# A change to a kernel

A Trainium2 kernel in raw Bass for eight cores. Each change is traced through the code before it is run; then its result is given, and at the end why.

## The inputs

From the reference program:

~~~python
D_MODEL = 1024
BATCH = 8
SEQ = 2048
DEPTH = 4
DEC_BATCH = 128
DEC_SEQ = 1
PAST_LEN = 16384
PAGE_SIZE = 128
CONV_WIDTH = D_MODEL // 2
CONV_HEADS = 8
CONV_K = 3
SSM_WIDTH = D_MODEL // 2
SSM_GROUP = 16
SSM_GROUPS = SSM_WIDTH // SSM_GROUP
SSM_STATE = 64
_FF_RAW = (8 * D_MODEL + 2) // 3
D_FF = ((_FF_RAW + 255) // 256) * 256
N_IN = 3 * CONV_WIDTH + SSM_WIDTH + 2 * D_MODEL
RMS_EPS = 1e-6
DT_MIN = 1e-3
DT_MAX = 1e-1
kernel_name = "gated_conv_s5_hybrid_step"
def setup_inputs(seed: int = 0) -> dict:
    key = jax.random.key(seed)
    ks = jax.random.split(key, 32)
    f32 = jnp.float32
    nrm = lambda k, s, sc: jax.random.normal(k, s, f32) * sc
    lam_im_base = jnp.pi * jnp.arange(SSM_STATE, dtype=f32)
    return {
        "x_prompt": nrm(ks[0], (BATCH, SEQ, D_MODEL), 1.0),
        "x_sample": nrm(ks[1], (DEC_BATCH, DEC_SEQ, D_MODEL), 1.0),
        "state_conv": nrm(ks[2], (DEPTH, DEC_BATCH, CONV_K - 1, CONV_WIDTH), 1.0),
        "state_ssm_re": nrm(ks[3], (DEPTH, DEC_BATCH, SSM_GROUPS, SSM_STATE), 0.5),
        "state_ssm_im": nrm(ks[4], (DEPTH, DEC_BATCH, SSM_GROUPS, SSM_STATE), 0.5),
        "norm1_g": 1.0 + nrm(ks[5], (DEPTH, D_MODEL), 0.02),
        "w_in": nrm(ks[6], (DEPTH, D_MODEL, N_IN), D_MODEL ** -0.5),
        "conv_w": nrm(ks[7], (DEPTH, CONV_K, CONV_WIDTH), CONV_K ** -0.5),
        "conv_b": nrm(ks[8], (DEPTH, CONV_WIDTH), 0.01),
        "ssm_lam_re": -0.5 + nrm(ks[9], (DEPTH, SSM_GROUPS, SSM_STATE), 0.01),
        "ssm_lam_im": lam_im_base + nrm(ks[10], (DEPTH, SSM_GROUPS, SSM_STATE), 0.01),
        "ssm_log_dt": jax.random.uniform(ks[11], (DEPTH, SSM_GROUPS), f32,
                                         math.log(DT_MIN), math.log(DT_MAX)),
        "ssm_b_re": nrm(ks[12], (DEPTH, SSM_GROUPS, SSM_STATE, SSM_GROUP), (2 * SSM_GROUP) ** -0.5),
        "ssm_b_im": nrm(ks[13], (DEPTH, SSM_GROUPS, SSM_STATE, SSM_GROUP), (2 * SSM_GROUP) ** -0.5),
        "ssm_c_re": nrm(ks[14], (DEPTH, SSM_GROUPS, SSM_GROUP, SSM_STATE), SSM_STATE ** -0.5),
        "ssm_c_im": nrm(ks[15], (DEPTH, SSM_GROUPS, SSM_GROUP, SSM_STATE), SSM_STATE ** -0.5),
        "ssm_d": nrm(ks[16], (DEPTH, SSM_WIDTH), 1.0),
        "w_glu": nrm(ks[17], (DEPTH, SSM_WIDTH, SSM_WIDTH), SSM_WIDTH ** -0.5),
        "b_glu": nrm(ks[18], (DEPTH, SSM_WIDTH), 0.01),
        "w_branch": nrm(ks[19], (DEPTH, CONV_WIDTH + SSM_WIDTH, D_MODEL), (D_MODEL // 2) ** -0.5),
        "w_out": nrm(ks[20], (DEPTH, D_MODEL, D_MODEL), (2 * DEPTH * D_MODEL) ** -0.5),
        "norm2_g": 1.0 + nrm(ks[21], (DEPTH, D_MODEL), 0.02),
        "w_gate_up": nrm(ks[22], (DEPTH, D_MODEL, 2 * D_FF), D_MODEL ** -0.5),
        "w_down": nrm(ks[23], (DEPTH, D_FF, D_MODEL), (2 * DEPTH * D_FF) ** -0.5),
        "final_g": 1.0 + nrm(ks[24], (D_MODEL,), 0.02),
    }
~~~

## The kernel

This version passes the check below. Parts that the changes do not touch are left out, as marked.

~~~python
import math
from contextlib import ExitStack
import numpy as np
import concourse.bass as bass
import concourse.mybir as mybir
from concourse.bass_utils import run_bass_kernel_spmd
F32 = mybir.dt.float32
BF16 = mybir.dt.bfloat16
ALU = mybir.AluOpType
AF = mybir.ActivationFunctionType
D = 1024
DEPTH = 4
NS = 16
# ... lines 14 to 16 left out
NCOL = 1040
# ... lines 18 to 20 left out
PTB = {"n1": 0, "n2": 32, "fg": 64, "cw": 72, "cb": 120, "bg": 136, "d": 152}
# ... lines 22 to 29 left out
def unit_table():
    u = []
    def win(tag, *c):
        u.append((tag, "w_in", 0, 8, list(c)))
    for f0 in range(2):
# ... lines 35 to 42 stand in the diff
    for j in range(8):
        if j % 2 == 0:
            u.append(("wb", "w_branch", 0, 8, [(128 * j, 256)]))
# ... lines 46 to 49 left out
    for (t0, nt) in FFN_PASSES:
# ... lines 51 to 57 left out
ULEN = [kt * sum(n for _, n in cols) for (_, _, _, kt, cols) in UNITS]
UOFF = [sum(ULEN[:i]) for i in range(NU)]
WLEN = sum(ULEN)
# ... lines 61 to 67 stand in the diff
    def mark(self, kind, *key, by=1):
        self.n[kind] = self.n.get(kind, 0) + by
        self.at[(kind,) + key] = self.n[kind]
        return self.sems[kind], by
# ... lines 72 to 74 left out
    def wait_ge(self, kind, *key):
        if self.counting:
            return
        v = self.counts.at[(kind,) + key]
        if self.seen.get(kind, 0) < v:
            self.seen[kind] = v
            self.eng.wait_ge(self.counts.sems[kind], v)
class Counting:
    def then_inc(self, sem, by):
        return self
    def wait_ge(self, sem, v):
        return self
# ... lines 87 to 92 left out
    def tensor_scalar(self, *a, **k):
        return self
# ... lines 95 to 98 left out
    def tensor_copy(self, *a, **k):
        return self
# ... lines 101 to 108 left out
    def dma_start(self, *a, **k):
        return self
def build():
    nc = bass.Bass("TRN2", target_bir_lowering=False, dynamic_dma_scratch_size=4096)
    def din(name, shape):
        return nc.dram_tensor(name, list(shape), F32, kind="ExternalInput").ap()
    def dout(name, shape):
        return nc.dram_tensor(name, list(shape), F32, kind="ExternalOutput").ap()
# ... lines 117 to 124 left out
    bch_in = din("bch", [DEPTH, 4, 32, 512])
# ... lines 126 to 132 left out
    chd = nc.dram_tensor("chd", [5, DEPTH, 4, 2, 2, 4, 64], F32, kind="Internal").ap()
    es = ExitStack()
    def sb(name, shape, dt=F32):
        return es.enter_context(nc.sbuf_tensor(name, list(shape), dt))
    X = sb("X", [128, 8, NCOL])
    H = sb("H", [128, 8, NCOL], BF16)
# ... lines 139 to 148 stand in the diff
    CAF = sb("CAF", [128, 2, 16, 9, 32], BF16)
    KF = sb("KF", [128, 16, 256], BF16)
    BXB = sb("BXB", [128, 2, 16, 32], BF16)
    PRS = sb("PRS", [128, 5, 512])
    AB = sb("AB", [128, 7, 64])
# ... lines 154 to 163 left out
    SNEW = sb("SNEW", [128, 2, 16, NS])
    SCV = sb("SCV", [128, 2, 4, NS])
    CINS = sb("CINS", [128, 4, NS])
# ... lines 167 to 172 stand in the diff
    sems = {k: es.enter_context(nc.semaphore(f"s_{k}")) for k in KINDS}
    sems.update({k: es.enter_context(nc.semaphore(f"d_{k}")) for k in dma_kinds})
    counts = Counts(sems)
    mark = counts.mark
    state = {"counting": True}
    BANK = {}
    SLOT = {}
    UNIT_END = {}
    def bc(ap, dims, off=0):
        return bass.AP(ap.tensor, ap.offset + off, [list(ap.ap[0])] + [list(x) for x in dims])
    def pcol(name, idx):
        r = PTB[name] + idx
        return PT[:, r:r + 1]
# ... lines 186 to 189 left out
    def has_s(it):
        return it // DEPTH == SAMPLE_HALF
# ... lines 192 to 215 left out
    def tensor(e):
        W = Waits(e, counts, state["counting"])
        rel = {}
        st = {"u": 0, "banks": list(range(8)), "i": 0}
# ... lines 220 to 226 left out
        def unit(tag):
            i = st["u"]
            ui = i % NU
            assert UNITS[ui][0] == tag, (tag, UNITS[ui])
            st["u"] = i + 1
            slot = i % NSLOT
            W.wait_ge(f"w{slot}", i)
            kt = UNITS[ui][3]
            return i, RING[:, slot, 0:ULEN[ui]].rearrange("p (k c) -> p k c", k=kt), kt
# ... lines 236 to 244 left out
        def by_row(outs, n_id, b, c0, n, banks, mid=None):
# ... lines 246 to 259 left out
        def sums(n_id, b, c0, n, bk=None):
            bk = ring() if bk is None else take(bk)
            BANK["sum", n_id, b] = bk
            for kt in range(8):
                W.wait_ge("sq", n_id, b, kt)
                ins = e.matmul(PS[:, bk, 0:n], lhsT=ONESB[:], rhs=H[:, kt, c0:c0 + n], start=kt == 0, stop=kt == 7)
            ins.then_inc(*mark("sum", n_id, b))
            rel[bk] = ("rstd", n_id, b, 0)
        def kf_taps(it, r):
            bk = take(7)
            W.wait_ge("caf", it, 7, 1)
            W.wait_ge("bxb", it, 1)
            for i in range(2):
                q = 2 * r + i
                for ri in range(2):
                    for s4 in range(4):
                        ins = e.matmul(PS[32 * s4:32 * s4 + 32, bk, 256 * i + 32 * s4:256 * i + 256], lhsT=BXB[:, ri, q, :],
                                       rhs=CAF[:, ri, q, 0:8 - s4, :], start=i == 0 and ri == 0, stop=ri == 1,
                                       tile_position=(0, 32 * s4), skip_group_check=True)
            ins.then_inc(*mark("kfp", it, r))
            rel[bk] = ("kfd", it, r)
        H8 = [(k, k) for k in range(8)]
        def state_in(it, f):
# ... lines 283 to 297 left out
        def state_out(it, f):
            hb = f % 2
# ... lines 300 to 319 left out
        def sample_in(it):
            b = ring()
            BANK[it, "sb"] = b
            W.wait_ge("vs", it, 3)
            for q in range(16):
                for ri in range(2):
# ... lines 326 to 332 stand in the diff
                e.matmul(PS[:, 2, NS * q:NS * q + NS], lhsT=KF[:, q, 0:128], rhs=VS[:, q, :], start=q == 0, stop=False, skip_group_check=True)
            W.wait_ge("sstb", it)
            for q in range(16):
# ... lines 336 to 340 left out
        def conv_in(it, w, f, b, c0, n):
            W.wait_ge("h", 2 * it, b, 7)
            proj(w, 0, H, H8, c0, n, ("cin", it, f, b), it, "c", f, b)
            proj(w, 1, H, H8, c0, n, ("vcp", it, f, b), it, "v", f, b)
# ... lines 345 to 357 left out
        def mixer(it, first_sums):
            blks = blocks(it)
            nb = len(blks)
            wz = [unit("zu"), unit("zu")]
            wc = unit("cv")
            st["banks"] = [0, 1, 2, 3]
            for b, (c0, n) in enumerate(blks):
                by_row([(wz[f // 2], f % 2, (it, "u", f, b), ("ut", it, f, b)) for f in range(4)], 2 * it, b, c0, n, (4, 5, 6, 7),
                       first_sums if b == 0 else None)
                conv_in(it, wc, 0, b, c0, n)
# ... lines 368 to 387 stand in the diff
            wg = None
            for i, (j, b) in enumerate(ahead):
                if b == 0:
# ... lines 391 to 432 left out
        def ffn(it):
            blks = blocks(it)
            nb = len(blks)
            n_id = 2 * it + 1
# ... lines 437 to 440 left out
            for pi, (t0, nt) in enumerate(FFN_PASSES):
                k0 = 0
                if pi == 0:
                    ws = [unit("fgu"), unit("fgu")]
                    w2 = unit("fgu")
                    for b, (c0, n) in enumerate(blks):
# ... lines 447 to 454 stand in the diff
                    w = unit("fgu")
                    for b, (c0, n) in enumerate(blks):
                        gu(w, t, b, c0, n)
# ... lines 458 to 479 left out
        for b, (c0, n) in enumerate(blocks(0)):
# ... lines 481 to 483 left out
        for it in range(NIT):
            blks = blocks(it)
            nb = len(blks)
# ... lines 487 to 498 left out
    def scalar(e):
        W = Waits(e, counts, state["counting"])
        rel = {}
        def act(out, in_, func, **kw):
            return e.activation(out=out, in_=in_, func=func, **kw)
# ... lines 504 to 509 left out
        def norm(it, which, n_id, b, c0, n):
# ... lines 511 to 517 left out
            for kt in range(8):
# ... lines 519 to 525 left out
                act(H[:, kt, c0:c0 + n], X[:, kt, c0:c0 + n], AF.Square).then_inc(*mark("sq", n_id, b, kt))
            i = slot(b, ("fgx", it, b, 7) if which == "fg" else ("h", n_id, b, 7), "rstd", n_id, b)
            W.wait_ge("sum", n_id, b)
# ... lines 529 to 558 stand in the diff
            for s4 in range(3):
                h = slice(32 * s4, 32 * s4 + 32)
                act(KF[h, 2 * r:2 * r + 2, 32 * s4 + 32:128], PS[h, 7, :].rearrange("p (q c) -> p q c", q=2)[:, :, 32 * s4 + 32:128],
                    AF.Copy).then_inc(*mark("kfa", it, r, s4))
        def mixer(it):
            half, l = half_of(it)
            blks = blocks(it)
            nb = len(blks)
# ... lines 567 to 569 left out
            def v_copy(f, b, c0, n):
                i = slot(b, ("cin", it, f, b), it, "v", f, b)
                W.wait_ge("proj", it, "v", f, b)
                act(SCR[:, i, 0:n], PS[:, BANK[it, "v", f, b], 0:n], AF.Copy).then_inc(*mark("vcp", it, f, b))
            def taps_begin(f):
                i = 4 + 2 * (f % 2)
                slot(i, ("ya", it, f, nb - 1), it, "acc", f)
                slot(i + 1, ("ya", it, f, nb - 1), it, "acc+", f)
                acc = bass.AP(SCR[:].tensor, SCR[:, i, :].offset, [list(SCR[:].ap[0]), [1, NCOL]])
# ... lines 579 to 585 stand in the diff
                    W.wait_ge("ssm", it, f, "y", rg // 2)
                    for s4 in range(4):
                        src = PS[32 * s4:32 * s4 + 32, 2 + rg // 2, 256 * (rg % 2):256 * (rg % 2) + 256].rearrange("p (h k) -> p h k", h=2)
                        dst = bc(R[32 * rg:32 * rg + 32, YS + f, 128 * s4:128 * s4 + 1], [[512, 2], [1, 128]])
                        act(dst, src, AF.Gelu).then_inc(*mark("ys", it, f, rg, s4))
# ... lines 591 to 598 stand in the diff
                    act(at, PS[:, BANK[it, name, j, b], 0:n], AF.Sigmoid).then_inc(*mark("gate", it, j, b, g))
            for b, (c0, n) in enumerate(blks):
                for f in range(4):
# ... lines 602 to 619 stand in the diff
                if i == nb - 1:
                    gelu(2)
                    if has_s(it):
                        W.wait_ge("ssm", it, "sy")
# ... lines 624 to 637 left out
        def ffn(it):
            blks = blocks(it)
            nb = len(blks)
            st = {"k": 0, "step": 0}
            g = tables(it + 1) if it + 1 < NIT else None
            nxt = next(g) if g is not None else None
            def step():
# ... lines 645 to 649 left out
            def silu(t, b, c0, n):
                i = slot(st["k"] % 5 + 3, ("g", it, t, b), it, "silu", t, b)
                st["k"] += 1
                W.wait_ge("proj", it, "g", t, b)
                act(SCR[:, i, 0:n], PS[:, BANK[it, "g", t, b], 0:n], AF.Silu).then_inc(*mark("silu", it, t, b))
            for pi, (t0, nt) in enumerate(FFN_PASSES):
# ... lines 656 to 663 stand in the diff
                        silu(t, b, c0, n)
                        step()
# ... lines 666 to 687 left out
        for b, (c0, n) in enumerate(blocks(0)):
            norm(0, "n1", 0, b, c0, n)
        for it in range(NIT):
# ... lines 691 to 702 left out
    STEP = {}
    def vector(e):
        W = Waits(e, counts, state["counting"])
        st = {"v": 0}
        def tt(out, a, b, op):
            return e.tensor_tensor(out=out, in0=a, in1=b, op=op)
        def stt(out, a, s, b, op0, op1):
            return e.scalar_tensor_tensor(out=out, in0=a, scalar=s, in1=b, op0=op0, op1=op1)
        def own():
            st["v"] += 1
            return mark("v", st["v"])
        def done():
            W.wait_ge("v", st["v"])
        def norm(it, which, n_id, b, c0, n, kts=range(8)):
            half, l = half_of(it)
            i = SLOT["rstd", n_id, b]
            W.wait_ge("rstd", n_id, b, 1)
            name = {"n1": ("n1", l * 8), "n2": ("n2", l * 8), "fg": ("fg", 0)}[which]
            for kt in kts:
                xb = x_before(it, which, kt, b)
                if xb is not None:
                    W.wait_ge(*xb)
                dst = X if which == "fg" else H
                m = mark("fgx", it, b, kt) if which == "fg" else mark("h", n_id, b, kt)
                stt(dst[:, kt, c0:c0 + n], X[:, kt, c0:c0 + n], pcol(name[0], name[1] + kt), SCR[:, i, 0:n], ALU.mult, ALU.mult).then_inc(*m)
        def add_x(it, what, j, b, c0, n):
            W.wait_ge("proj", it, what, j, b)
            prev = {"wo": ("x", it - 1, "fd1", j, b), "fd0": ("x", it, "wo", j, b), "fd1": ("x", it, "fd0", j, b)}[what]
            if what == "wo" and it % DEPTH == 0:
                x_loaded(W, it // DEPTH, b, c0, n, j)
# ... lines 733 to 749 stand in the diff
            yield
            e.tensor_copy(TW[:, 1, :, 0:1], AB[:, 5, q0:q0 + 16].rearrange("p (q o) -> p q o", o=1)).then_inc(*own())
            done()
            n_ = 1
            tb = PRS[:].rearrange("p a b -> p (a b)")
            while n_ < 128:
# ... lines 756 to 773 left out
                done()
                tt(TW[:, 1, :, n_:2 * n_], z1, z2, ALU.add).then_inc(*(own() if n_ < 64 else mark("tw", it)))
                done()
# ... lines 777 to 847 stand in the diff
            for s4 in range(4):
                h = slice(32 * s4, 32 * s4 + 32)
                m = mark("kfd", it, r) if s4 == 3 else own()
                tt(KF[h, 2 * r:2 * r + 2, 32 * s4:32 * s4 + 32], PS[h, 7, :].rearrange("p (q c) -> p q c", q=2)[:, :, 32 * s4:32 * s4 + 32],
                   PRS[h, 3, :].rearrange("p (q c) -> p q c", q=16)[:, 2 * r:2 * r + 2, :], ALU.add).then_inc(*m)
        def mixer(it):
            half, l = half_of(it)
            blks = blocks(it)
# ... lines 856 to 898 stand in the diff
                W.wait_ge("tap", it, f)
                for b, (c0, n) in enumerate(blks):
                    W.wait_ge("proj", it, "zb", f, b)
                    tt(R[:, YA + f, c0:c0 + n], acc[:, c0:c0 + n], PS[:, BANK[it, "zb", f, b], 0:n], ALU.mult).then_inc(*mark("ya", it, f, b))
            def scan(f):
                hb = f % 2
# ... lines 905 to 923 left out
            def scan_rest(f):
                hb = f % 2
# ... lines 926 to 949 left out
                tt(HC[:, l, 0, qs], o1(v1[:, 0]), o1(v2[:, 0]), ALU.subtract).then_inc(*own())
                tt(HC[:, l, 1, qs], o1(v1[:, 1]), o1(v2[:, 1]), ALU.add).then_inc(*mark("scan", it, f, "end"))
            def sample_ssm():
                ar = bc(AB[:, 0, 16 * l:16 * l + 16], [[1, 16], [0, NS]])
                ai = bc(AB[:, 1, 16 * l:16 * l + 16], [[1, 16], [0, NS]])
                t1 = PRS[:, 0, 0:256].rearrange("p (q t) -> p q t", t=NS)
# ... lines 956 to 973 stand in the diff
                    W.wait_ge("ssm", it - 1, 3, "y", 1)
                for c in range(c0 // 128, min(c0 + n, 1024) // 128):
                    hs, s4 = c // 4, c % 4
                    for rg in range(4):
                        e.tensor_copy(V[32 * s4:32 * s4 + 32].rearrange("p (f r) h k -> p r f h k", f=4)[:, rg, :, hs],
                                      R[32 * rg:32 * rg + 32, UT:UT + 4, 128 * c:128 * c + 128]).then_inc(*mark("vu", it, c, rg))
# ... lines 980 to 983 left out
            def merge(j, b, c0, n):
# ... lines 985 to 991 left out
                tt(R[:, MT[j], c0:c0 + n], ga, gs, ALU.add).then_inc(*mark("m", it, j, b))
            if it:
                W.wait_ge("tap", it - 1, 3)
            for b, (c0, n) in enumerate(blks):
# ... lines 996 to 1016 stand in the diff
            for b, (c0, n) in enumerate(blks):
                for mo in range(4):
# ... lines 1019 to 1026 left out
        def tail(it, what, which, n_it, n_id):
            blks = blocks(it)
            nb = len(blks)
            for b, (c0, n) in enumerate(blks):
# ... lines 1031 to 1035 left out
                else:
                    pc0, pn = blks[b - 1]
                    norm(n_it, which, n_id, b - 1, pc0, pn, range(0, 2))
                    add_x(it, what, TAILJ[2], b, c0, n)
# ... lines 1040 to 1046 stand in the diff
            st["step"] = 0
            g = tables(it + 1) if it + 1 < NIT else None
            def step():
# ... lines 1050 to 1053 left out
            def glu(t, t0, b, c0, n):
                i = SLOT[it, "silu", t, b]
                W.wait_ge("silu", it, t, b)
                W.wait_ge("proj", it, "up", t, b)
                tt(R[:, t - t0, c0:c0 + n], SCR[:, i, 0:n], PS[:, BANK[it, "up", t, b], 0:n], ALU.mult).then_inc(*mark("g", it, t, b))
            for pi, (t0, nt) in enumerate(FFN_PASSES):
# ... lines 1060 to 1067 stand in the diff
                        glu(t, t0, b, c0, n)
                        step()
                if pi == 1 and g is not None:
# ... lines 1071 to 1079 left out
        def parameters():
# ... lines 1081 to 1147 left out
            e.tensor_copy(TP[:, 0:8, :], PS[0:64, 5:7, :].rearrange("p b (z c) -> p (b z) c", z=4)).then_inc(*own())
            e.tensor_copy(TP[:, 8:10, :], PS[0:64, 7, 0:256].rearrange("p (z c) -> p z c", z=2)).then_inc(*mark("pv", "tp"))
        W.wait_ge("msk")
# ... lines 1151 to 1159 stand in the diff
            for j in range(4):
                if j % 2 == 0:
                    for b, (c0, n) in enumerate(blks):
# ... lines 1163 to 1174 left out
        W = Waits(e, counts, state["counting"])
# ... lines 1176 to 1196 left out
    def sync(e):
        W = Waits(e, counts, state["counting"])
# ... lines 1199 to 1204 left out
        def prep_loads(it):
            l = it % DEPTH
            stb = GS[:, 0].rearrange("p q (z x) -> p (q z) x", z=2).rearrange("p (z q) x -> p z (q x)", z=2)
            stc = GS[:, 1].rearrange("p q (z x) -> p (q z) x", z=2).rearrange("p (z q) x -> p z (q x)", z=2)
            if it:
# ... lines 1210 to 1230 stand in the diff
            l = it % DEPTH
            if l:
                W.wait_ge("snew", it - 1)
                W.wait_ge("sstb", it - 1)
                W.wait_ge("tap", it - 1, 3)
# ... lines 1236 to 1248 left out
        for b, (c0, n) in enumerate(blocks(0)):
            load_x(0, b, c0, n)
        W.wait_ge("pv", "tp")
        for z in range(10):
            m, ri = z // 2, z % 2
# ... lines 1254 to 1257 left out
        for it in range(NIT):
# ... lines 1259 to 1288 left out
    for _ in range(2):
# ... lines 1290 to 1303 left out
def kernel(**inp):
# ... lines 1305 to 1320 left out
    pt = f(np.concatenate([rows(inp["norm1_g"], 32), rows(inp["norm2_g"], 32), rows(inp["final_g"], 8), rows(inp["conv_w"], 48),
# ... lines 1322 to 1324 left out
    lam = f(np.stack([state(inp["ssm_lam_re"]), state(inp["ssm_lam_im"]), ldt], 0).transpose(3, 4, 0, 1, 2).reshape(128, 3, 64))
    bb = np.stack([f(inp["ssm_b_re"]), f(inp["ssm_b_im"])], 1).reshape(DEPTH, 2, 4, 4, 2, 64, 16)
    bst = f(bb.transpose(0, 4, 5, 1, 2, 3, 6).reshape(DEPTH, 128, 2, 256))
    bch = f(bb.transpose(0, 2, 4, 6, 1, 3, 5).reshape(DEPTH, 4, 32, 512))
    cc = np.stack([f(inp["ssm_c_re"]), f(inp["ssm_c_im"])], 1).reshape(DEPTH, 2, 16, 2, 16, 64)
    cst = f(cc.transpose(0, 3, 5, 1, 2, 4).reshape(DEPTH, 128, 2, 256))
# ... lines 1331 to 1359 left out
~~~

## The check

Each version is built for the chip and then run in the instruction-level simulator with its race detector on. The run must end, and the outputs must be finite and agree with the reference within bounds. A version can fail by a data race, a semaphore race, a deadlock, NaN or inf, wrong values, a read of memory that it has not written, or a refusal by the build. The simulator fills memory that was never written with NaN and refuses most reads of bytes that still belong to an earlier tile. The race detector takes semaphore waits and drains, with what follows from them, as order. Queue order serves between TensorE's matmuls and transposes, except in the row-tile case below; on another engine it does not order a compute instruction's write after an earlier compute instruction's read, whatever the distance. It also counts as data races, when nothing orders them, two engines on one PSUM bank and 32-partition quadrant, reads included; two matmuls from different row tiles of one tiling mode into one bank and quadrant; and two Pool instructions in which different Q7 cores both read or both write the same 16 partitions, the cores being counted from each operand's start partition. A wait on an engine's compute instruction covers its earlier compute instructions. Most reads of SBUF or PSUM bytes last written under another tensor's name are refused, padding included.

## Change 1, to the kernel above

~~~diff
--- before.py
+++ after.py
@@ -35,8 +35,8 @@
         win("zu", (1536 + 256 * f0, 256))
     for f in range(4):
         win("cv", (512 + 128 * f, 128), (1024 + 128 * f, 128))
-        if f % 2 == 0:
-            win("zb", (128 * f, 256))
+        if f % 2:
+            win("zb", (128 * f - 128, 256))
     for j in range(3):
         win("gg", (2048 + 128 * j, 128), (3072 + 128 * j, 128))
     u.append(("glu", "w_glu", 0, 4, [(0, 512)]))
@@ -61,7 +61,7 @@
 KINDS = ("proj", "ssm", "sum", "kfp", "par",
          "ut", "vcp", "acc", "ys", "gate", "sig", "silu", "sq", "rstd", "wbf", "bxb", "caf", "kfa", "sstb", "pex",
          "v", "cin", "tap", "ya", "h", "x", "utg", "m", "g", "hbf", "scan", "tw", "cm", "kfd", "fgx", "snew", "pv",
-         "msk", "vu", "vs", "dd")
+         "msk", "vu", "vs", "dd", "snc")
 class Counts:
     def __init__(self, sems):
         self.sems, self.at, self.n = sems, {}, {}
@@ -139,10 +139,11 @@
     R = sb("R", [128, 16, NCOL], BF16)
     RING = sb("RING", [128, NSLOT, 2048], BF16)
     SCR = sb("SCR", [128, NSCR, 520])
-    CIN = sb("CIN", [128, 256 + NCOL])
+    CIN0 = sb("CIN", [128, 256 + NCOL])
     TW = sb("TW", [128, 2, 16, 128])
     GS = sb("GS", [128, 2, 4, 128])
-    HBF = sb("HBF", [128, 2, 2, 4, 129], BF16)
+    HB2 = sb("HBF", [128, 2, 1032], BF16)
+    HBF = HB2[:].rearrange("p h (r q k) -> p h r q k", r=2, q=4)
     V = sb("V", [128, 16, 2, 128], BF16)
     VS = sb("VS", [128, 16, NS], BF16)
     WBF = sb("WBF", [128, 2, 2, 16, 128], BF16)
@@ -167,6 +168,12 @@
     PS = es.enter_context(nc.psum_tensor("ps", [128, 8, 512], F32))
     CH = R[:, 0:2, :].rearrange("p a b -> p (a b)").bitcast(F32)[:, 0:640].rearrange("p (z c) -> p z c", z=10)
     TP = R[0:64, 12:16, :].rearrange("p a b -> p (a b)").bitcast(F32)[:, 0:1280].rearrange("p (z c) -> p z c", z=10)
+    CIN1 = R[:, 12:16, :].rearrange("p a b -> p (a b)").bitcast(F32)[:, 0:256 + NCOL]
+    CINB = (CIN0[:], CIN1)
+    VF = V[:].rearrange("p q h k -> p (q h k)").bitcast(F32).rearrange("p (f x) -> p f x", f=4)
+    HF = [HB2[:, hb, :].bitcast(F32)[:, 0:512] for hb in range(2)]
+    PW = (CIN0[:, 0:512], CIN0[:, 512:1024], PRS[:, 1, :], PRS[:, 2, :])
+    PA = (HF[0], HF[1], PRS[:, 0, :], HF[0])
     dma_kinds = ([f"w{i}" for i in range(NSLOT)] + [f"lx{b}{k}" for b in range(3) for k in range(2)]
                  + ["lxs", "lam", "pt", "bst", "cst", "pbt", "pw", "pa4", "sst", "scv",
                     "chd", "yst", "ystb", "scs0", "scs1", "ssn", "out"])
@@ -326,7 +333,7 @@
                     ins = e.matmul(PS[:, b, 256 * ri + NS * q:256 * ri + NS * q + NS], lhsT=WBF[:, 1, ri, q, :], rhs=VS[:, q, :],
                                    start=q == 0 and ri == 0, stop=True, skip_group_check=True)
             ins.then_inc(*mark("ssm", it, "sb"))
-            rel[b] = ("snew", it)
+            rel[b] = ("snc", it)
         def sample_out(it):
             take(2)
             for q in range(16):
@@ -368,20 +375,27 @@
             st["banks"] = [4, 5, 6, 7]
             wb_ = None
             for f in range(4):
+                if f < 3:
+                    wc = unit("cv")
+                    for b, (c0, n) in enumerate(blks):
+                        conv_in(it, wc, f + 1, b, c0, n)
+                if it:
+                    state_in(it, f)
                 if f % 2 == 0:
                     wb_ = unit("zb")
                 for b, (c0, n) in enumerate(blks):
                     proj(wb_, f % 2, H, H8, c0, n, ("ya", it, f, b), it, "zb", f, b)
-                if f < 3:
-                    wc = unit("cv")
-                    for b, (c0, n) in enumerate(blks):
-                        conv_in(it, wc, f + 1, b, c0, n)
-                if it == 0 and f == 0:
-                    for r in range(8):
-                        kf_taps(0, r)
-                state_in(it, f)
-                if f == 1 or f == 2:
+                if it and (f == 1 or f == 2):
                     state_out(it, f - 1)
+            if it == 0:
+                for r in range(8):
+                    kf_taps(0, r)
+                state_in(0, 0)
+                state_in(0, 1)
+                state_out(0, 0)
+                state_in(0, 2)
+                state_out(0, 1)
+                state_in(0, 3)
             if has_s(it):
                 sample_in(it)
             ahead = [(j, b) for j in range(3) for b in range(nb)][:6 if nb == 2 else 7]
@@ -447,8 +461,9 @@
                         outs = []
                         for t in range(2):
                             outs += [(ws[t], 0, (it, "g", t, b), ("silu", it, t, b)), (ws[t], 1, (it, "up", t, b), ("g", it, t, b))]
-                        by_row(outs, n_id, b, c0, n, [0, 1, 2, 3] if b % 2 == 0 else [4, 5, 6, 0],
-                               (lambda: sums(n_id, nb - 1, *blks[nb - 1], 6)) if b == 0 else None)
+                        by_row(outs, n_id, b, c0, n, [0, 1, 2, 3] if b % 2 == 0 else [4, 5, 6, 7],
+                               (lambda: sums(n_id, nb - 1, *blks[nb - 1], 7)) if b == 0 else None)
+                    for b, (c0, n) in enumerate(blks):
                         gu(w2, 2, b, c0, n)
                     k0 = 3
                 for t in range(t0 + k0, t0 + nt):
@@ -529,30 +544,39 @@
             act(SCR[:, i, 0:n], PS[:, BANK["sum", n_id, b], 0:n], AF.Ln, bias=EPSC[:, 0:1], scale=1.0 / D).then_inc(*mark("rstd", n_id, b, 0))
             W.wait_ge("rstd", n_id, b, 0)
             act(SCR[:, i, 0:n], SCR[:, i, 0:n], AF.Exp, scale=-0.5).then_inc(*mark("rstd", n_id, b, 1))
-        def tables(it):
-            w = [PRS[:, 1, :].rearrange("p (z x) -> p z x", z=2), PRS[:, 2, :].rearrange("p (z x) -> p z x", z=2)]
-            stc = GS[:, 1].rearrange("p q (z x) -> p (q z) x", z=2).rearrange("p (z q) x -> p z (q x)", z=2)
-            def v4(t):
-                return t.rearrange("p z (q c) -> p z q c", q=16)
+        PQ = [PRS[:, z, :].rearrange("p (z q c) -> p z q c", z=2, q=16) for z in range(5)]
+        STC = GS[:, 1].rearrange("p q (z x) -> p (q z) x", z=2).rearrange("p (z q) x -> p z (q x)", z=2).rearrange("p z (q c) -> p z q c", q=16)
+        def inputs(it):
             for f in range(4):
                 for hs in (1, 0):
                     for g2 in range(2):
                         yield ("cm", it, "w", f, hs)
                         W.wait_ge("cm", it, "w", f, hs)
-                        act(WBF[:, hs, :, 4 * f:4 * f + 4, 64 * g2:64 * g2 + 64], w[1 - hs].rearrange("p z (q x) -> p z q x", q=4), AF.Copy,
+                        src = VF[:, f, :] if hs else PW[f]
+                        act(WBF[:, hs, :, 4 * f:4 * f + 4, 64 * g2:64 * g2 + 64], src.rearrange("p (z q x) -> p z q x", z=2, q=4), AF.Copy,
                             scale=MG2[:, g2:g2 + 1]).then_inc(*mark("wbf", it, f, hs, g2))
+        def outputs_begin(it):
             for g2 in range(2):
                 h = slice(64 * g2, 64 * g2 + 64)
                 yield ("cm", it, "bx")
                 W.wait_ge("cm", it, "bx")
-                act(BXB[h, :, :, 16 * g2:16 * g2 + 16], v4(w[0])[h], AF.Copy).then_inc(*mark("bxb", it, g2))
-            for m in range(9):
-                src = stc if m == 0 else w[m % 2]
+                act(BXB[h, :, :, 16 * g2:16 * g2 + 16], PQ[1][h], AF.Copy).then_inc(*mark("bxb", it, g2))
+            yield from outputs(it, 0, 0)
+        def outputs(it, m0, m1):
+            for m in range(m0, m1 + 1):
+                src = STC if m == 0 else PQ[1 + m % 2]
                 for g2 in range(2):
                     h = slice(64 * g2, 64 * g2 + 64)
                     yield ("cm", it, "c", m)
                     W.wait_ge("cm", it, "c", m)
-                    act(CAF[h, :, :, m, 16 * g2:16 * g2 + 16], v4(src)[h], AF.Copy).then_inc(*mark("caf", it, m, g2))
+                    act(CAF[h, :, :, m, 16 * g2:16 * g2 + 16], src[h], AF.Copy).then_inc(*mark("caf", it, m, g2))
+        def tables(it):
+            yield from inputs(it)
+            yield from outputs_begin(it)
+            yield from outputs(it, 1, 8)
+        def run(g):
+            for _ in g:
+                pass
         def kf_taps(it, r):
             W.wait_ge("kfp", it, r)
             act(KF[:, 2 * r:2 * r + 2, 128:256], PS[:, 7, :].rearrange("p (q c) -> p q c", q=2)[:, :, 128:256], AF.Copy).then_inc(*mark("kfa", it, r, 3))
@@ -579,7 +603,7 @@
                 ncol = 1040 if has_s(it) else 1024
                 for b in range(nb):
                     W.wait_ge("cin", it, f, b)
-                act(acc[:, 0:ncol], CIN[:, 256:256 + ncol], AF.Identity, scale=pcol("cw", l * 12 + 8 + f),
+                act(acc[:, 0:ncol], CINB[f % 2][:, 256:256 + ncol], AF.Identity, scale=pcol("cw", l * 12 + 8 + f),
                     bias=pcol("cb", l * 4 + f)).then_inc(*mark("acc", it, f))
             def gelu(f):
                 for rg in range(4):
@@ -591,8 +615,6 @@
             def gate(j, b, c0, n):
                 if j == 0:
                     W.wait_ge("ssm", it, 3, "b")
-                    if has_s(it):
-                        W.wait_ge("ssm", it, "sb")
                 for (name, (kind, i, at), g) in zip(("ga", "gs"), gate_at(it, j, b, n), range(2)):
                     slot((kind, i) if kind == "wbg" else i, ("m", it, j, b), it, name, j, b)
                     W.wait_ge("proj", it, name, j, b)
@@ -602,18 +624,27 @@
                     W.wait_ge("proj", it, "u", f, b)
                     act(R[:, UT + f, c0:c0 + n], PS[:, BANK[it, "u", f, b], 0:n], AF.Copy).then_inc(*mark("ut", it, f, b))
                 v_copy(0, b, c0, n)
+            if it == 0:
+                run(inputs(0))
             for f in range(4):
                 taps_begin(f)
                 if f < 3:
                     for b, (c0, n) in enumerate(blks):
                         v_copy(f + 1, b, c0, n)
-                if it == 0 and f == 0:
-                    for _ in tables(0):
-                        pass
-                    for r in range(8):
-                        kf_taps(0, r)
-                if f == 1 or f == 2:
+                if it == 0:
+                    run(outputs_begin(0) if f == 0 else outputs(0, 2 * f - 1, 2 * f if f < 3 else 8))
+                elif f == 1 or f == 2:
                     gelu(f - 1)
+            if it == 0:
+                for r in range(8):
+                    kf_taps(0, r)
+                gelu(0)
+                gelu(1)
+            if has_s(it):
+                W.wait_ge("ssm", it, "sb")
+                if l:
+                    W.wait_ge("ssn", it - 1)
+                act(SNEW[:].rearrange("p r q t -> p (r q t)"), PS[:, BANK[it, "sb"], :], AF.Copy).then_inc(*mark("snc", it))
             ahead = [(j, b) for j in range(3) for b in range(nb)][:6 if nb == 2 else 7]
             for i, (j, b) in enumerate(ahead):
                 gate(j, b, *blks[b])
@@ -656,8 +687,10 @@
                 k0 = 0
                 if pi == 0:
                     for b, (c0, n) in enumerate(blks):
-                        for t in range(3):
+                        for t in range(2):
                             silu(t, b, c0, n)
+                    for b, (c0, n) in enumerate(blks):
+                        silu(2, b, c0, n)
                     k0 = 3
                 for t in range(t0 + k0, t0 + nt):
                     for b, (c0, n) in enumerate(blks):
@@ -733,17 +766,10 @@
             else:
                 W.wait_ge(*prev)
             tt(X[:, j, c0:c0 + n], X[:, j, c0:c0 + n], PS[:, BANK[it, what, j, b], 0:n], ALU.add).then_inc(*mark("x", it, what, j, b))
-        def tables(it):
-            l = it % DEPTH
-            q0 = 16 * l
-            ach = PRS[:, 0, :].rearrange("p (z x) -> p z x", z=2)
-            w = [PRS[:, 1, :].rearrange("p (z x) -> p z x", z=2), PRS[:, 2, :].rearrange("p (z x) -> p z x", z=2)]
-            P = PRS[:, 3, :].rearrange("p (z x) -> p z x", z=2)
-            Q = PRS[:, 4, :].rearrange("p (z x) -> p z x", z=2)
-            stb = GS[:, 0].rearrange("p q (z x) -> p (q z) x", z=2).rearrange("p (z q) x -> p z (q x)", z=2)
-            stc = GS[:, 1].rearrange("p q (z x) -> p (q z) x", z=2).rearrange("p (z q) x -> p z (q x)", z=2)
-            def swap(t):
-                return bass.AP(t.tensor, t.offset + 256, [list(t.ap[0]), [-256, 2], [1, 256]])
+        PQ = [PRS[:, z, :].rearrange("p (z x) -> p z x", z=2) for z in range(5)]
+        STB, STC = (GS[:, z].rearrange("p q (z x) -> p (q z) x", z=2).rearrange("p (z q) x -> p z (q x)", z=2) for z in range(2))
+        def turns(it):
+            q0 = 16 * (it % DEPTH)
             if it:
                 W.wait_ge("scan", it - 1, 3, "end")
             e.tensor_copy(TW[:, 0, :, 0:1], AB[:, 4, q0:q0 + 16].rearrange("p (q o) -> p q o", o=1)).then_inc(*own())
@@ -777,71 +803,79 @@
                 if n_ == 64:
                     W.wait_ge("tw", it)
                 n_ *= 2
-            def cmul(out, s, mr, mi, *name):
-                yield
-                tt(P, s, mr, ALU.mult).then_inc(*own())
-                yield
-                tt(Q, swap(s), mi, ALU.mult).then_inc(*own())
-                yield
-                done()
-                tt(out[:, 0, :], P[:, 0, :], Q[:, 0, :], ALU.subtract).then_inc(*own())
-                yield
-                tt(out[:, 1, :], P[:, 1, :], Q[:, 1, :], ALU.add).then_inc(*mark("cm", it, *name))
-                STEP["cm", it, *name] = st["step"]
-                W.wait_ge("cm", it, *name)
             yield
-            wr = bc(w[1], [[0, 2], [1, 256]])
-            wi = bc(w[1], [[0, 2], [1, 256]], 256)
-            ar = bc(ach, [[0, 2], [1, 256]])
-            ai = bc(ach, [[0, 2], [1, 256]], 256)
+        def cmul(it, out, s, mr, mi, *name):
+            P, Q = PQ[3], PQ[4]
+            yield
+            tt(P, s, mr, ALU.mult).then_inc(*own())
+            yield
+            tt(Q, bass.AP(s.tensor, s.offset + 256, [list(s.ap[0]), [-256, 2], [1, 256]]), mi, ALU.mult).then_inc(*own())
+            yield
+            done()
+            tt(out[:, 0, :], P[:, 0, :], Q[:, 0, :], ALU.subtract).then_inc(*own())
+            yield
+            tt(out[:, 1, :], P[:, 1, :], Q[:, 1, :], ALU.add).then_inc(*mark("cm", it, *name))
+            STEP["cm", it, *name] = st["step"]
+            W.wait_ge("cm", it, *name)
+        def inputs(it):
             for f in range(4):
-                for k in ("pbt", "pw", "pa4"):
-                    W.wait_ge(k, it, f)
-                yield from cmul(w[0], w[0], wr, wi, "w", f, 1)
-                yield from cmul(w[1], w[0], ar, ai, "w", f, 0)
+                pb, pw = (t.rearrange("p (z x) -> p z x", z=2) for t in (VF[:, f, :], PW[f]))
+                W.wait_ge("pbt", it, f)
+                W.wait_ge("pw", it, f)
+                yield from cmul(it, pb, pb, bc(PW[f], [[0, 2], [1, 256]]), bc(PW[f], [[0, 2], [1, 256]], 256), "w", f, 1)
+                W.wait_ge("pa4", it, f)
+                yield from cmul(it, pw, pb, bc(PA[f], [[0, 2], [1, 256]]), bc(PA[f], [[0, 2], [1, 256]], 256), "w", f, 0)
+        def v4(t):
+            return t.rearrange("p z (q c) -> p z q c", q=16)
+        def cmul_s(it, out, s, zr, zi, conj, *name):
+            P, Q = PQ[3], PQ[4]
+            q0 = 16 * (it % DEPTH)
             def cmr(z):
                 return bc(AB[:, z, q0:q0 + 16], [[0, 2], [1, 16], [0, 16]])
-            def v4(t):
-                return t.rearrange("p z (q c) -> p z q c", q=16)
-            def cmul_s(out, s, zr, zi, conj, *name):
-                yield
-                tt(v4(P), v4(s), cmr(zr), ALU.mult).then_inc(*own())
-                yield
-                sw = bass.AP(s.tensor, s.offset + 256, [list(s.ap[0]), [-256, 2], [16, 16], [1, 16]])
-                tt(v4(Q), sw, cmr(zi), ALU.mult).then_inc(*own())
-                yield
-                done()
-                tt(out[:, 0, :], P[:, 0, :], Q[:, 0, :], ALU.add if conj else ALU.subtract).then_inc(*own())
-                yield
-                tt(out[:, 1, :], P[:, 1, :], Q[:, 1, :], ALU.subtract if conj else ALU.add).then_inc(*mark("cm", it, *name))
-                STEP["cm", it, *name] = st["step"]
-                W.wait_ge("cm", it, *name)
+            yield
+            tt(v4(P), v4(s), cmr(zr), ALU.mult).then_inc(*own())
+            yield
+            sw = bass.AP(s.tensor, s.offset + 256, [list(s.ap[0]), [-256, 2], [16, 16], [1, 16]])
+            tt(v4(Q), sw, cmr(zi), ALU.mult).then_inc(*own())
+            yield
+            done()
+            tt(out[:, 0, :], P[:, 0, :], Q[:, 0, :], ALU.add if conj else ALU.subtract).then_inc(*own())
+            yield
+            tt(out[:, 1, :], P[:, 1, :], Q[:, 1, :], ALU.subtract if conj else ALU.add).then_inc(*mark("cm", it, *name))
+            STEP["cm", it, *name] = st["step"]
+            W.wait_ge("cm", it, *name)
+        def outputs_begin(it):
             W.wait_ge("bst", it)
-            W.wait_ge("wbf", it, 3, 1, 1)
-            yield from cmul_s(w[0], stb, 2, 3, False, "bx")
+            W.wait_ge("wbf", it, 2, 0, 1)
+            yield from cmul_s(it, PQ[1], STB, 2, 3, False, "bx")
             yield
             W.wait_ge("cst", it)
-            e.tensor_scalar(out=stc[:, 1, :], in0=stc[:, 1, :], scalar1=-1.0, scalar2=None, op0=ALU.mult, op1=ALU.bypass).then_inc(*mark("cm", it, "c", 0))
+            e.tensor_scalar(out=STC[:, 1, :], in0=STC[:, 1, :], scalar1=-1.0, scalar2=None, op0=ALU.mult, op1=ALU.bypass).then_inc(*mark("cm", it, "c", 0))
             STEP["cm", it, "c", 0] = st["step"]
             W.wait_ge("cm", it, "c", 0)
-            s = stc
             W.wait_ge("wbf", it, 3, 0, 1)
-            for m in range(8):
-                if m == 0:
-                    o = w[1]
-                else:
-                    if m == 1:
-                        W.wait_ge("bxb", it, 1)
-                    else:
-                        W.wait_ge("caf", it, m - 1, 1)
-                    o = w[0] if s is w[1] else w[1]
-                yield from cmul_s(o, s, 0, 1, True, "c", m + 1)
-                s = o
+        def outputs(it, m0, m1):
+            for m in range(m0, m1 + 1):
+                if m == 2:
+                    W.wait_ge("bxb", it, 1)
+                if m > 2:
+                    W.wait_ge("caf", it, m - 2, 1)
+                yield from cmul_s(it, PQ[1 + m % 2], STC if m == 1 else PQ[1 + (m - 1) % 2], 0, 1, True, "c", m)
+        def skips(it):
             yield
             done()
-            r0 = PTB["d"] + q0
+            r0 = PTB["d"] + 16 * (it % DEPTH)
             tt(PRS[:, 3, :].rearrange("p (q c) -> p q c", q=16), bc(ID32[:, 0:1], [[0, 16], [1, 32]]), bc(PT[:, r0:r0 + 1], [[1, 16], [0, 32]]),
                ALU.mult).then_inc(*mark("dd", it))
+        def tables(it):
+            yield from turns(it)
+            yield from inputs(it)
+            yield from outputs_begin(it)
+            yield from outputs(it, 1, 8)
+            yield from skips(it)
+        def run(g):
+            for _ in g:
+                pass
         def kf_skip(it, r):
             W.wait_ge("dd", it)
             W.wait_ge("kfa", it, r, 2)
@@ -856,43 +890,40 @@
             nb = len(blks)
             sample = has_s(it)
             def cin(f):
-                if f:
-                    W.wait_ge("tap", it, f - 1)
-                elif it:
-                    W.wait_ge("tap", it - 1, 3)
                 for b, (c0, n) in enumerate(blks):
                     cin1(f, b, c0, n)
             def cin1(f, b, c0, n):
                 W.wait_ge("proj", it, "c", f, b)
                 W.wait_ge("vcp", it, f, b)
-                if f:
-                    W.wait_ge("acc", it, f - 1)
-                elif it:
-                    W.wait_ge("acc", it - 1, 3)
-                tt(CIN[:, 256 + c0:256 + c0 + n], PS[:, BANK[it, "c", f, b], 0:n], SCR[:, SLOT[it, "v", f, b], 0:n], ALU.mult).then_inc(*mark("cin", it, f, b))
+                if f > 1 or it:
+                    before = (it, f - 2) if f > 1 else (it - 1, f + 2)
+                    W.wait_ge("acc", *before)
+                    W.wait_ge("tap", *before)
+                tt(CINB[f % 2][:, 256 + c0:256 + c0 + n], PS[:, BANK[it, "c", f, b], 0:n], SCR[:, SLOT[it, "v", f, b], 0:n], ALU.mult).then_inc(*mark("cin", it, f, b))
             def taps(f):
+                CB = CINB[f % 2]
                 w0, w1 = pcol("cw", l * 12 + f), pcol("cw", l * 12 + 4 + f)
                 acc = bass.AP(SCR[:].tensor, SCR[:, SLOT[it, "acc", f], :].offset, [list(SCR[:].ap[0]), [1, NCOL]])
                 def row(a):
-                    return CIN[:, 128 * a:128 * a + 256].rearrange("p (r k) -> p r k", r=2)
+                    return CB[:, 128 * a:128 * a + 256].rearrange("p (r k) -> p r k", r=2)
                 W.wait_ge("cin", it, f, nb - 1)
                 e.tensor_copy(row(0)[:, :, 1:128], row(8)[:, :, 0:127]).then_inc(*own())
                 e.tensor_copy(row(0)[:, :, 0:1], CONVST[:, l, :, f:f + 1]).then_inc(*own())
                 done()
                 e.tensor_copy(CONVST[:, l, :, f:f + 1], row(8)[:, :, 127:128]).then_inc(*own())
                 W.wait_ge("acc", it, f)
-                stt(acc[:, 0:1024], CIN[:, 128:1152], w1, acc[:, 0:1024], ALU.mult, ALU.add).then_inc(*own())
+                stt(acc[:, 0:1024], CB[:, 128:1152], w1, acc[:, 0:1024], ALU.mult, ALU.add).then_inc(*own())
                 done()
                 if sample:
                     sa = acc[:, 1024:1040]
                     if f == 0 and it % DEPTH:
                         W.wait_ge("scs1", it - 1)
-                    e.tensor_copy(CINS[:, f, :], CIN[:, 1280:1296]).then_inc(*mark("tap", it, f, "s"))
+                    e.tensor_copy(CINS[:, f, :], CB[:, 1280:1296]).then_inc(*mark("tap", it, f, "s"))
                     W.wait_ge("scv", l)
                     stt(sa, SCV[:, 1, f, :], w1, sa, ALU.mult, ALU.add).then_inc(*own())
                     done()
                     stt(sa, SCV[:, 0, f, :], w0, sa, ALU.mult, ALU.add).then_inc(*own())
-                stt(acc[:, 0:1024], CIN[:, 0:1024], w0, acc[:, 0:1024], ALU.mult, ALU.add).then_inc(*mark("tap", it, f))
+                stt(acc[:, 0:1024], CB[:, 0:1024], w0, acc[:, 0:1024], ALU.mult, ALU.add).then_inc(*mark("tap", it, f))
             def ya(f):
                 acc = bass.AP(SCR[:].tensor, SCR[:, SLOT[it, "acc", f], :].offset, [list(SCR[:].ap[0]), [1, NCOL]])
                 done()
@@ -956,18 +987,16 @@
                 t2 = PRS[:, 0, 256:512].rearrange("p (q t) -> p q t", t=NS)
                 W.wait_ge("sst", l)
                 W.wait_ge("scan", it, 3, "end")
-                if l:
-                    W.wait_ge("ssn", it - 1)
+                W.wait_ge("snc", it)
                 for ri in range(2):
                     tt(t1, SST[:, ri], ar, ALU.mult).then_inc(*own())
                     tt(t2, SST[:, 1 - ri], ai, ALU.mult).then_inc(*own())
                     done()
-                    tt(SNEW[:, ri], t1, t2, ALU.subtract if ri == 0 else ALU.add).then_inc(*own())
+                    tt(SNEW[:, ri], SNEW[:, ri], t1, ALU.add).then_inc(*own())
                     done()
-                W.wait_ge("ssm", it, "sb")
-                for ri in range(2):
-                    tt(SNEW[:, ri], SNEW[:, ri], PS[:, BANK[it, "sb"], 256 * ri:256 * ri + 256].rearrange("p (q t) -> p q t", t=NS),
-                       ALU.add).then_inc(*(mark("snew", it) if ri else own()))
+                    tt(SNEW[:, ri], SNEW[:, ri], t2, ALU.subtract if ri == 0 else ALU.add).then_inc(*(mark("snew", it) if ri else own()))
+                    if ri == 0:
+                        done()
             def spread(b, c0, n):
                 W.wait_ge("ut", it, 3, b)
                 if it and b == 0:
@@ -996,21 +1025,26 @@
                 spread(b, c0, n)
                 cin1(0, b, c0, n)
             taps(0)
-            ya(0)
             cin(1)
             if it == 0:
-                st["step"] = 0
-                for _ in tables(0):
-                    pass
+                for f in range(4):
+                    ya(f)
+                    run(outputs_begin(0) if f == 0 else outputs(0, 2 * f - 1, 2 * f if f < 3 else 8))
+                    if f < 3:
+                        taps(f + 1)
+                    if f < 2:
+                        cin(f + 2)
+                run(skips(0))
                 for r in range(8):
                     kf_skip(0, r)
             for f in range(4):
                 scan(f)
-                if f < 3:
-                    taps(f + 1)
-                    ya(f + 1)
+                if it:
+                    ya(f)
+                    if f < 3:
+                        taps(f + 1)
                 scan_rest(f)
-                if f < 2:
+                if it and f < 2:
                     cin(f + 2)
             if sample:
                 sample_ssm()
@@ -1040,7 +1074,8 @@
                     norm(n_it, which, n_id, b - 1, pc0, pn, range(2, 4))
                     add_x(it, what, TAILJ[3], b, c0, n)
                     norm(n_it, which, n_id, b - 1, pc0, pn, range(4, 8))
-            norm(n_it, which, n_id, nb - 1, *blks[nb - 1])
+            if which != "n2":
+                norm(n_it, which, n_id, nb - 1, *blks[nb - 1])
         def ffn(it):
             blks = blocks(it)
             nb = len(blks)
@@ -1060,8 +1095,12 @@
                 k0 = 0
                 if pi == 0:
                     for b, (c0, n) in enumerate(blks):
-                        for t in range(3):
+                        if b == nb - 2:
+                            norm(it, "n2", 2 * it + 1, nb - 1, *blks[nb - 1])
+                        for t in range(2):
                             glu(t, t0, b, c0, n)
+                    for b, (c0, n) in enumerate(blks):
+                        glu(2, t0, b, c0, n)
                     k0 = 3
                 for t in range(t0 + k0, t0 + nt):
                     for b, (c0, n) in enumerate(blks):
@@ -1151,9 +1190,12 @@
         e.tensor_reduce(out=MG2[:], in_=IDF[:].rearrange("p (r g c) -> p g r c", r=4, g=2), axis=mybir.AxisListType.XY, op=ALU.add).then_inc(*own())
         e.tensor_reduce(out=ID32[:], in_=IDF[:].rearrange("p (r c) -> p c r", r=4), axis=mybir.AxisListType.X, op=ALU.add).then_inc(*own())
         parameters()
+        st["step"] = 0
+        run(turns(0))
         W.wait_ge("pt")
         for b, (c0, n) in enumerate(blocks(0)):
             norm(0, "n1", 0, b, c0, n)
+        run(inputs(0))
         for it in range(NIT):
             blks = blocks(it)
             mixer(it)
@@ -1210,21 +1252,22 @@
                 W.wait_ge("scan", it - 1, 3, "end")
             e.dma_start(out=stb, in_=bst_in[l]).then_inc(*mark("bst", it, by=16))
             e.dma_start(out=stc, in_=c_in[l]).then_inc(*mark("cst", it, by=16))
-            W.wait_ge("tw", it)
-            if it == 0:
+            if it:
+                W.wait_ge("ssm", it - 1, 3, "y", 1)
+                W.wait_ge("tap", it - 1, 3)
+            else:
                 W.wait_ge("chd", 0)
             for f in range(4):
-                if f:
-                    W.wait_ge("wbf", it, f - 1, 1, 1)
-                    W.wait_ge("cm", it, "w", f - 1, 0)
-                e.dma_start(out=PRS[:, 1, :], in_=bc4(bch_in, l * 65536 + f * 16384, [[0, 4], [512, 32], [1, 512]])).then_inc(*mark("pbt", it, f, by=16))
+                if f == 2:
+                    W.wait_ge("tw", it)
                 o = l * 4096 + f * 1024
+                e.dma_start(out=VF[:, f, :], in_=bc4(bch_in, l * 65536 + f * 16384, [[0, 4], [512, 32], [1, 512]])).then_inc(*mark("pbt", it, f, by=16))
                 for s4 in range(4):
-                    e.dma_start(out=PRS[32 * s4:32 * s4 + 32, 0, :], in_=bc4(chd, 4 * 16384 + o, [[512, 2], [0, 16], [1, 512]])).then_inc(*mark("pa4", it, f, by=16))
-                if f:
-                    W.wait_ge("wbf", it, f - 1, 0, 1)
+                    e.dma_start(out=PW[f][32 * s4:32 * s4 + 32], in_=bc4(chd, (3 - s4) * 16384 + o, [[512, 2], [0, 16], [1, 512]])).then_inc(*mark("pw", it, f, by=16))
+                if f == 3:
+                    W.wait_ge("cm", it, "w", 0, 0)
                 for s4 in range(4):
-                    e.dma_start(out=PRS[32 * s4:32 * s4 + 32, 2, :], in_=bc4(chd, (3 - s4) * 16384 + o, [[512, 2], [0, 16], [1, 512]])).then_inc(*mark("pw", it, f, by=16))
+                    e.dma_start(out=PA[f][32 * s4:32 * s4 + 32], in_=bc4(chd, 4 * 16384 + o, [[512, 2], [0, 16], [1, 512]])).then_inc(*mark("pa4", it, f, by=16))
         def bc4(t, off, dims):
             return bass.AP(t.tensor, t.offset + off, [list(x) for x in dims])
         def sample_in(it):
~~~

### Trace

Step 1. Hunks, in order.
- `unit_table`: "zb" moves behind the odd "cv".
- `KINDS`: "snc" is added.
- Buffers: CIN0; CIN1 over R rows 12:16; HB2/HBF; VF over V; HF over HB2; PW over CIN0 and PRS 1, 2; PA over HF and PRS 0.
- PE `sample_in`: the bank is released by "snc". PE mixer: conv runs before zb, and `kf_taps(0)` and the state calls follow the f loop when it is 0. PE ffn: banks 4-7, `gu(w2)` in a second loop.
- ACT: `tables` is split into inputs/outputs; CINB in `taps_begin`; `run(inputs(0))` in the mixer; the copy of PS to SNEW; the silu order.
- DVE: `tables` is split; CINB; SNEW accumulation; mixer order; late n2 norm; `turns(0)` and `inputs(0)` before the loop.
- SP `prep_loads`: new destinations VF, PW, PA, and new waits.

Step 2. Unit order. The table after zu gives cv0, cv1, zb(0,256), cv2, cv3, zb(256,256). PE takes cv0 before the loop. At f=0 it takes cv1 and then zb, at f=1 cv2, at f=2 cv3 and then zb, and at f=3 nothing. The tags match at each `assert UNITS[ui][0] == tag`, and f=1 uses column half 1 of the first zb. Closed.

Step 3. Views. V is 16*2*128 = 4096 bf16, or 2048 fp32, which makes VF [128,4,512]. An HB2 row is 1032 bf16, or 516 fp32, and 512 are taken. R rows 12:16 give 4160 bf16, or 2080 fp32, and 1296 are taken. CIN0 columns 0:1024 hold PW[0] and PW[1]. All aliases keep one tensor's name. SBUF growth is nil. Legal.

Step 4. CIN1 against TP at it=0. `cin1(1, ...)` has no `before` wait, and TP is read by the chd DMAs. SP does `W.wait_ge("chd", 0)` before the pw DMAs, and DVE waits for `"pw", 0, f` in `inputs(0)`, before the mixer. Assuming the unseen mark of "chd",0 covers the DMAs that read TP, the order holds.

Step 5. PRS in `prep_loads`. PW[2], PW[3] and PA[2] lie in PRS, which `turns` uses as `tb`. The f==2 branch waits for "tw". PA[3] reuses HF[0] only after `W.wait_ge("cm", it, "w", 0, 0)`. That mark is on the last instruction of the product that reads PA[0]. Closed by those lines. No cycle appears either: at it=0 "tw" comes from `run(turns(0))`, ahead of `inputs(0)` on DVE.

Step 6. One `inputs` trip on DVE, f=0. The first `cmul` forms P and Q from VF[0] and PW[0], waits through `done()`, writes VF[0], marks "cm",0,"w",0,1 and waits for it. The second reads VF[0] and PA[0], and writes PW[0]. The trips f=1 to f=3 repeat this. After `run(inputs(0))`, VF[0..3] and PW[0..3] all hold values that ACT must still copy into WBF. No wait on "wbf" stands in the new `inputs`; the old chain reused one buffer and had SP wait for "wbf".

Step 7. When does ACT read them at it=0? ACT's mixer first runs, for each block, four `act(R[:, UT + f, ...]).then_inc(*mark("ut", it, f, b))` and `v_copy(0, b, c0, n)`. Only then comes `if it == 0: run(inputs(0))`, whose copies read `VF[:, f, :] if hs else PW[f]` and mark "wbf".

Step 8. What does DVE do next? After `run(inputs(0))` it enters `mixer(0)`: for each block `spread(b, c0, n)` and then `cin1(0, b, c0, n)`. `spread` waits for `"ut", it, 3, b`; its other wait is under `if it and b == 0`, so it is skipped. It then runs `e.tensor_copy(V[32 * s4:32 * s4 + 32]...)`, and V is the memory of VF.

Does the "ut" wait cover ACT's reads? A wait covers ACT's instructions up to the mark. "ut",0,3,0 is marked in the first block, before all 16 `inputs` copies. The copies come later in ACT's program, so no.

Step 9. Could another wait close it? ACT's own waits for "cm",0,"w" point from DVE's earlier products to ACT, the wrong way. DVE's earlier norm waits for rstd marks from before the mixer. PE's u projections wait on h and bank releases; the releases printed here are "ut" marks, which also precede. The first DVE wait on "wbf" is in `outputs_begin`, `W.wait_ge("wbf", it, 2, 0, 1)`. It runs after `spread`, `cin1(0)`, `taps(0)`, `cin(1)` and `ya(0)`. Nothing orders the V write after ACT's read of VF. The Trainium skill's overview page states that engines run in parallel and synchronize only through semaphores.

With c=0, hs=0, s4=0, `spread` writes partitions 0:32 over every f, columns h=0, k=0..127 of each q. Those bytes lie inside VF[f], so the overlap is real.

Step 10. Same hole in CIN0. `cin1(0, b)` at it=0 waits for "proj" and for "vcp",0,0,b. The vcp mark also precedes `run(inputs(0))` on ACT. It writes CIN0 from column 256 on, over PW[0] 256:512 and all of PW[1], which ACT reads for hs=0. The `before` wait is skipped because f=0 and it=0. A second race of one kind.

Step 11. Later iterations. For it>0 `tables(it)` runs on ACT during `ffn(it-1)`, ahead of that iteration's "ut" marks, so `spread`'s wait covers the reads. The hole is only at it=0.

Step 12. Does it=0 hang before that? PE goes cv1, zb0, cv2, zb1, cv3, zb2, zb3. DVE goes cin 0, taps 0, cin 1, ya 0, tables, taps 1, cin 2, ya 1, tables, taps 2, cin 3, ya 2. Bank releases follow the same order. ACT's `taps_begin(2)` waits for ya 0, which DVE has reached. ACT's chunk m=1..2 pairs with DVE's at f=1, and DVE's m=3 needs caf 1, already given there. No cycle is seen.

Step 13. The sample path. ACT copies bank "sb" to SNEW and marks "snc"; DVE waits for "snc" and adds t1, then subtracts t2 (ri == 0) or adds it, with `done()` between each. The next ri writes t1 after `done()`. PE reuses the bank on "snc". In order.

Step 14. FFN. DVE's late n2 norm stands at `b == nb - 2`, before that block's glu. PE's `sums` for the last block is called in by_row of b=0, and its bank 7 is released by "rstd". PE's b=1 needs h, and DVE issues that norm before glu of block nb-2; with nb=2 that is before any glu. No stall is seen.

Step 15. Weighing. The build finds nothing illegal in the printed lines, and no hang precedes the fault. The V/VF pair at it=0 is unordered on every schedule, and CIN0/PW likewise. Wrong WBF values could follow, but the race detector should speak first. Forecast: a data race between DVE's `spread` write and ACT's `inputs` read.

Verdict before the run: it fails with a data race (chance of passing: 4 in 100).

### Result

The version failed with a semaphore race.

~~~text
SemaphoreRace: DVE (I-30531) waits for semaphore $158 d_pbt >= 16, which can be met by SP (I-39718) (incremented it to 16) and also by SP (I-39737) (incremented it to 48): on hardware the wait may pass after either.
~~~

## Trying a fix

DVE's wait in `inputs(0)` for f=0 needs `d_pbt` at 16. I-39718 is that load; I-39737, which brings 48, is the f=2 load. In the new `prep_loads`, loads 0 and 1 go out together and load 2 waits only for "tw", which DVE marks before `inputs(0)`. Partial increments of later loads can therefore fill the count. The removed waits on "wbf" and "cm" had separated them. `pw` and `pa4` share the slip. Each f needs its own semaphore, which keeps the loads in flight together; the next iteration's loads follow "scan", hence all these waits. The patch also mends the race of steps 8 to 10: ACT's reads of VF and PW must precede its "ut" and "vcp" marks. A DVE wait before `spread` could block bank releases.

~~~diff
--- before.py
+++ after.py
@@ -176,5 +176,6 @@
     PA = (HF[0], HF[1], PRS[:, 0, :], HF[0])
     dma_kinds = ([f"w{i}" for i in range(NSLOT)] + [f"lx{b}{k}" for b in range(3) for k in range(2)]
-                 + ["lxs", "lam", "pt", "bst", "cst", "pbt", "pw", "pa4", "sst", "scv",
+                  + [f"{k}{f}" for k in ("pbt", "pw", "pa4") for f in range(4)]
+                  + ["lxs", "lam", "pt", "bst", "cst", "sst", "scv",
                     "chd", "yst", "ystb", "scs0", "scs1", "ssn", "out"])
     sems = {k: es.enter_context(nc.semaphore(f"s_{k}")) for k in KINDS}
@@ -620,4 +621,6 @@
                     W.wait_ge("proj", it, name, j, b)
                     act(at, PS[:, BANK[it, name, j, b], 0:n], AF.Sigmoid).then_inc(*mark("gate", it, j, b, g))
+            if it == 0:
+                run(inputs(0))
             for b, (c0, n) in enumerate(blks):
                 for f in range(4):
@@ -625,6 +628,4 @@
                     act(R[:, UT + f, c0:c0 + n], PS[:, BANK[it, "u", f, b], 0:n], AF.Copy).then_inc(*mark("ut", it, f, b))
                 v_copy(0, b, c0, n)
-            if it == 0:
-                run(inputs(0))
             for f in range(4):
                 taps_begin(f)
@@ -821,8 +822,8 @@
             for f in range(4):
                 pb, pw = (t.rearrange("p (z x) -> p z x", z=2) for t in (VF[:, f, :], PW[f]))
-                W.wait_ge("pbt", it, f)
-                W.wait_ge("pw", it, f)
+                W.wait_ge(f"pbt{f}", it, f)
+                W.wait_ge(f"pw{f}", it, f)
                 yield from cmul(it, pb, pb, bc(PW[f], [[0, 2], [1, 256]]), bc(PW[f], [[0, 2], [1, 256]], 256), "w", f, 1)
-                W.wait_ge("pa4", it, f)
+                W.wait_ge(f"pa4{f}", it, f)
                 yield from cmul(it, pw, pb, bc(PA[f], [[0, 2], [1, 256]]), bc(PA[f], [[0, 2], [1, 256]], 256), "w", f, 0)
         def v4(t):
@@ -1262,11 +1263,11 @@
                     W.wait_ge("tw", it)
                 o = l * 4096 + f * 1024
-                e.dma_start(out=VF[:, f, :], in_=bc4(bch_in, l * 65536 + f * 16384, [[0, 4], [512, 32], [1, 512]])).then_inc(*mark("pbt", it, f, by=16))
+                e.dma_start(out=VF[:, f, :], in_=bc4(bch_in, l * 65536 + f * 16384, [[0, 4], [512, 32], [1, 512]])).then_inc(*mark(f"pbt{f}", it, f, by=16))
                 for s4 in range(4):
-                    e.dma_start(out=PW[f][32 * s4:32 * s4 + 32], in_=bc4(chd, (3 - s4) * 16384 + o, [[512, 2], [0, 16], [1, 512]])).then_inc(*mark("pw", it, f, by=16))
+                    e.dma_start(out=PW[f][32 * s4:32 * s4 + 32], in_=bc4(chd, (3 - s4) * 16384 + o, [[512, 2], [0, 16], [1, 512]])).then_inc(*mark(f"pw{f}", it, f, by=16))
                 if f == 3:
                     W.wait_ge("cm", it, "w", 0, 0)
                 for s4 in range(4):
-                    e.dma_start(out=PA[f][32 * s4:32 * s4 + 32], in_=bc4(chd, 4 * 16384 + o, [[512, 2], [0, 16], [1, 512]])).then_inc(*mark("pa4", it, f, by=16))
+                    e.dma_start(out=PA[f][32 * s4:32 * s4 + 32], in_=bc4(chd, 4 * 16384 + o, [[512, 2], [0, 16], [1, 512]])).then_inc(*mark(f"pa4{f}", it, f, by=16))
         def bc4(t, off, dims):
             return bass.AP(t.tensor, t.offset + off, [list(x) for x in dims])
~~~

Each wait now counts only its own 16 or 64, and the next increment of that semaphore comes after "scan". Nine semaphores are added; the named one is $158, with eleven DMA kinds after it, so 256 should hold. ACT's earlier `inputs(0)` depends only on DVE products that await SP loads, and "ut" and "vcp" then cover its reads. Left-out users of the old kinds or another hidden fault remain the risk. Passing is somewhat more likely than not. Chance of passing: 66 in 100.

The patched version passed the check.

The run confirms the two repairs together: with a semaphore for each `f` and ACT's `run(inputs(0))` moved up, the check passes, though the patched version was not run on a chip. The separate semaphores cure the reported fault. The move was not tested alone. It gives up the overlap of ACT's "ut" copies with the `inputs(0)` products at `it` 0. That a DVE wait before `spread` "could block bank releases" rests on left-out block counts.

## Why change 1 failed

The rule: while transfers share a semaphore, a wait for a count proves the earlier one landed only if later increments are ordered after that wait, or after the increments it counted. The message gives it, and the Trainium skill's DMA page settles the chip: two transfers in flight on one semaphore can pass a wait before the first has landed. The source `[[0, 4], ...]` suggests k = 4, so each "pbt" load likely posts 12 of its 16 at once.

Before the change, `W.wait_ge("wbf", it, f - 1, 1, 1)` and `W.wait_ge("cm", it, "w", f - 1, 0)` held each trip's loads behind DVE's waits of the trip before.

The race of steps 8 to 10, which no run reported, has its own rule: a wait does not cover what the marking engine runs after the mark.

The trace in hindsight. Step 5 missed the fault. It visited `prep_loads`, quoted the "tw" wait and `W.wait_ge("cm", it, "w", 0, 0)`, and asked only whether buffers are reused safely and whether a cycle arises. It did not ask whether DVE's waits on "pbt", "pw" and "pa4" can tell one trip's loads from a later trip's. Step 6 noted that the old chain "had SP wait for "wbf"", yet drew only the buffer consequence.

Writing the totals beside the removed waits would have shown it: 16, 32, 48, 64 for "pbt" with nothing from DVE's wait back to SP, while `mark` returns the same `self.sems[kind]` for every `f`.

Steps 7 to 10 found another fault, `spread` and `cin1` over VF and PW that ACT still reads; the message does not report it, and no run had it alone. Step 15 and the verdict forecast that data race, and so named the wrong class of failure. In the patched version ACT's `run(inputs(0))` stands before its "ut" and "vcp" marks, so the waits already in `spread` and `cin1` cover those reads.

To carry over. When a change removes waits between DMA loads that share a semaphore, list the semaphore's total after each load. Then check that every later increment is ordered after the earlier wait, or after the increments which that wait counts. Separate buffers do not supply that order.
